# A change to a kernel

A Trainium2 kernel in raw Bass. Each change is traced through the code before it is run; then its result is given, and at the end why.

## The inputs

From the reference program:

~~~python
D_MODEL = 1024
BATCH = 1
SEQ = 256
DEPTH = 2
N_MIXERS = 3
D_FF = 2816
RMS_EPS = 1e-6
S5_WIDTH = D_MODEL
S5_GROUP = 16
S5_GROUPS = S5_WIDTH // S5_GROUP
S5_STATE = 64
S5_CHUNK = 128
S5_DT_MIN = 1e-3
S5_DT_MAX = 1e-1
SB_HEAD_DIM = 64
SB_HEADS = D_MODEL // SB_HEAD_DIM
SB_BLOCK = 128
LRU_WIDTH = D_MODEL
LRU_BLOCK_WIDTH = 256
LRU_BLOCKS = LRU_WIDTH // LRU_BLOCK_WIDTH
LRU_CONV = 4
LRU_C = 8.0
N_S5 = len(range(0, DEPTH, N_MIXERS))
N_SB = len(range(1, DEPTH, N_MIXERS))
N_LRU = len(range(2, DEPTH, N_MIXERS))
kernel_name = "hybrid_s5_stickbreak_rglru_macaron"
~~~

The reference program's inputs, by name, type and shape:

~~~text
x: float32 [1, 256, 1024]
ffn1_norm: float32 [2, 1024]
ffn1_w_in: float32 [2, 1024, 5632]
ffn1_w_out: float32 [2, 2816, 1024]
mix_norm: float32 [2, 1024]
ffn2_norm: float32 [2, 1024]
ffn2_w_in: float32 [2, 1024, 5632]
ffn2_w_out: float32 [2, 2816, 1024]
final_norm: float32 [1024]
s5_w_in: float32 [1, 1024, 1024]
s5_lam_re: float32 [1, 64, 64]
s5_lam_im: float32 [1, 64, 64]
s5_log_dt: float32 [1, 64]
s5_b_re: float32 [1, 64, 64, 16]
s5_b_im: float32 [1, 64, 64, 16]
s5_c_re: float32 [1, 64, 16, 64]
s5_c_im: float32 [1, 64, 16, 64]
s5_d: float32 [1, 1024]
s5_w_out: float32 [1, 1024, 2048]
sb_w_qkv: float32 [1, 1024, 3072]
sb_w_out: float32 [1, 1024, 1024]
lru_w_in: float32 [0, 1024, 2048]
lru_conv_w: float32 [0, 4, 1024]
lru_conv_b: float32 [0, 1024]
lru_w_a: float32 [0, 4, 256, 256]
lru_b_a: float32 [0, 4, 256]
lru_w_x: float32 [0, 4, 256, 256]
lru_b_x: float32 [0, 4, 256]
lru_lambda: float32 [0, 1024]
lru_w_out: float32 [0, 1024, 1024]
~~~

## The kernel

This version passes the check below. Parts that the changes do not touch are left out, as marked.

~~~python
import math
from contextlib import ExitStack
import concourse.bass as bass
from concourse import mybir
F32, F32R, BF16, I32 = mybir.dt.float32, mybir.dt.float32r, mybir.dt.bfloat16, mybir.dt.int32
ALU = mybir.AluOpType
ACT = mybir.ActivationFunctionType
P = 128
SEQ = 256
D = 1024
DF = 2816
KB = D // P
NF = DF // P
EPS = 1e-6
RAW = 3
RING = 4
FFN_UNITS = 3 * NF
S5_IN, S5_OUT = KB, 2 * KB
FFN_BASE = [0, FFN_UNITS + S5_IN + S5_OUT]
S5_BASE = FFN_UNITS
FFN_BASE += [FFN_BASE[1] + FFN_UNITS]
ATT_BASE = FFN_BASE[2] + FFN_UNITS
FFN_BASE += [ATT_BASE + 4 * KB]
UNITS = FFN_BASE[3] + FFN_UNITS
BODY = 4
PREP_TURNS = range(2, NF)
TURNS = (NF - 2) // BODY
WIDE_TURNS = BODY * TURNS - 1
assert (NF - 2) % BODY == 0 and (3 * BODY) % RAW == 0 and (3 * BODY) % RING == 0
STEP_ARRAYS, S5_ARRAYS = 4, 5
GROUP, STATE = 16, 64
PAIRS = 32
CH = 2 * GROUP
STEPS = 4
CHUNKS = SEQ // STEPS
QUARTERS = 4
# ... lines 37 to 43 stand in the diff
assert 2 ** len(ROTATIONS) == CHUNKS
HEAD = 64
NEG = -1e30
# ... lines 47 to 52 left out
def trunk(nc, x_in, gains, wstream, lam_re, lam_im, log_dt, b_re, b_im, c_re, c_im, skip, out):
    with ExitStack() as ctx:
        def sb(name, shape, dt=F32):
            return ctx.enter_context(nc.sbuf_tensor(name, shape, dt))
        def sem(name):
            return ctx.enter_context(nc.semaphore(name))
# ... lines 59 to 63 left out
        g_hi, g_lo = g_both[:, 0], g_both[:, 1]
        h_hi = sb("h_hi", [P, 2, SEQ], F32R)
        h_lo = sb("h_lo", [P, 2, SEQ], F32R)
        tmp = sb("tmp", [P, 2, 4, SEQ])
# ... lines 68 to 74 left out
        par = sb("par", [P, 20, PAIRS])
        par_i = sb("par_i", [P, PAIRS], I32)
        skip_col = sb("skip_col", [P, BLOCKS])
        with nc.sbuf_tensor("low_part", [P, 4096], F32) as low:
# ... lines 79 to 81 left out
        with nc.sbuf_tensor("s5_memory", [P, 26 * 1024], F32) as arena:
            pass
        state_in = [low[:, :].rearrange("p (a s) -> p a s", a=PAIRS),
                    arena[:, 0:4096].rearrange("p (a s) -> p a s", a=PAIRS)]
        toep = arena[:, 4096:8192].rearrange("p (a s) -> p a s", a=PAIRS)
        state_out = arena[:, 8192:16384].rearrange("p (r a s) -> p r a s", r=2, a=PAIRS)
        b_pow = arena[:, 16384:24576].rearrange("p (r a s) -> p r a s", r=2, a=PAIRS)
        c_zero = arena[:, 24576:26624].rearrange("p (r a s) -> p r a s", r=2, a=PAIRS)
        b_raw = arena[:, 0:1024].rearrange("p (r a h) -> p r a h", r=2, a=PAIRS)
        c_raw = arena[:, 1024:2048].rearrange("p (r a h) -> p r a h", r=2, a=PAIRS)
        dense = [arena[:, 4096 + 2048 * k:6144 + 2048 * k].rearrange("p (a j h) -> p a j h", a=PAIRS, j=STEPS)
                 for k in range(2)]
        powers = arena[:, 2048:2560].rearrange("p (w j r a) -> p w j r a", w=2, j=STEPS, r=2)
# ... lines 95 to 101 stand in the diff
        own_u = arena[:, 25600:26624].rearrange("p (k t n) -> p k t n", k=2, t=2)
        mod = tmp[:, :, :, :].rearrange("p a b t -> p (a b t)").rearrange("p (k n) -> p k n", k=4)
        v = sb("v", [P, 2, D])
# ... lines 105 to 108 left out
        sp_hi = sb("sp_hi", [P, 2, 384], F32R)
        sp_lo = sb("sp_lo", [P, 2, 384], F32R)
# ... lines 111 to 114 left out
        big = sb("big", [P, P])
        r_col = sb("r_col", [P, 2])
        ident_b = sb("ident_b", [P, P], BF16)
# ... lines 118 to 123 stand in the diff
        raw_in = [sem(f"raw_in{s}") for s in range(RAW)]
        hi_ready, lo_ready, unit_done = sem("hi_ready"), sem("lo_ready"), sem("unit_done")
        x_loaded = [sem(f"x_loaded{h}") for h in range(KB // 2)]
        first_half = [sem(f"first_half{unit}") for unit in range(2)]
        half_hi, half_lo, ones_ready = sem("half_hi"), sem("half_lo"), sem("ones_ready")
        gain_loaded, s5_loaded, steps_loaded = sem("gain_loaded"), sem("s5_loaded"), sem("steps_loaded")
        x_ready, ghi_ready, g_ready = sem("x_ready"), sem("ghi_ready"), sem("g_ready")
        sq_ready, sq_added = sem("sq_ready"), sem("sq_added")
        sum_ready, rstd_ready = sem("sum_ready"), sem("rstd_ready")
        root_ready = sem("root_ready")
        acc_ready = sem("acc_ready")
        gu_scaled, silu_ready, h_ready = sem("gu_scaled"), sem("silu_ready"), sem("h_ready")
        low_copied, gu_summed = sem("low_copied"), sem("gu_summed")
        hhi_ready, hlo_ready = sem("hhi_ready"), sem("hlo_ready")
        const_ready, eps_ready = sem("const_ready"), sem("eps_ready")
        par_ready, par_act, par_dve = sem("par_ready"), sem("par_act"), sem("par_dve")
        powers_ready, dense_ready, padded = sem("powers_ready"), sem("dense_ready"), sem("padded")
        turned, turned_read, kernels_done = sem("turned"), sem("turned_read"), sem("kernels_done")
        toep_act, toep_dve = sem("toep_act"), sem("toep_dve")
        rot_started, rot_ready = sem("rot_started"), sem("rot_ready")
        u_copied, u_moved, turned_back = sem("u_copied"), sem("u_moved"), sem("turned_back")
        rotated, unrotated, state_cleared = sem("rotated"), sem("unrotated"), sem("state_cleared")
        zeroed, skip_ready, own_done = sem("zeroed"), sem("skip_ready"), sem("own_done")
        u_ready, inflow_done, inflow_read = sem("u_ready"), sem("inflow_done"), sem("inflow_read")
        v_scanned, state_ready = sem("v_scanned"), sem("state_ready")
        y_done, z_ready, z_turned = sem("y_done"), sem("z_ready"), sem("z_turned")
        m_hi_ready, m_ready = sem("m_hi_ready"), sem("m_ready")
        sg_ready, mix_read = sem("sg_ready"), sem("mix_read")
        rcol_done, rcol_ready, v_ready = sem("rcol_done"), sem("rcol_ready"), sem("v_ready")
        att_const, qk_ready, logits_done = sem("att_const"), sem("qk_ready"), sem("logits_done")
        az_ready, ez_ready, ln_ready = sem("az_ready"), sem("ez_ready"), sem("ln_ready")
        sp_ready, arg_done = sem("sp_ready"), sem("arg_done")
        wts_ready, o_done = sem("wts_ready"), sem("o_done")
        dve_step, pool_step = sem("dve_step"), sem("pool_step")
        xg_ready, y_ready, stored = sem("xg_ready"), sem("y_ready"), sem("stored")
# ... lines 159 to 161 left out
        def turned_z(q):
            return acc[:, q, :].rearrange("p (j t c) -> p t c j", j=STEPS, t=2)
        def two_squares(p):
            return tmp[:, p % 2, 0:2, :].rearrange("p k t -> p (k t)")
# ... lines 166 to 170 left out
            return (state_in[k // 8][:, 4 * (k % 8):4 * (k % 8) + 4, :],
                    mx[:, k % 2, :].rearrange("p (a s) -> p a s", a=4))
        def out_bank(cb):
# ... lines 174 to 179 stand in the diff
        def slot(ring, unit):
            return unit % ring
        @block.sync
        def _(sp):
            def load(unit, s, turn):
                if turn is not None:
                    sp.wait_ge(lo_ready, turn)
# ... lines 187 to 190 left out
            for h in range(2):
                half = slice(D // 2 * h, D // 2 * (h + 1))
# ... lines 193 to 212 left out
            for h in range(KB // 2):
                sp.wait_ge(y_ready, h + 1)
                sp.dma_start(out[:, 2 * h:2 * h + 2, :], g_out[:, 2 * h:2 * h + 2, :]).then_inc(stored, 16)
            sp.wait_ge(stored, 16 * (KB // 2))
        @block.scalar
        def _(act):
            def split_hi(unit, s_raw, s_ring, known=None):
                act.wait_ge(raw_in[s_raw], 16 * (known if known is not None else unit // RAW + 1))
                if not isinstance(unit, int) or unit >= RING:
                    act.wait_ge(unit_done, unit - RING + 1)
                act.activation(w_hi[:, s_ring, :], raw[:, s_raw, :], ACT.Copy).then_inc(hi_ready, 1)
            def split_after(done):
                if done + RING < UNITS:
                    n = done + RING
                    split_hi(n, n % RAW, n % RING)
            def silu(n, f):
                act.wait_ge(gu_scaled, NF * n + f + 1)
# ... lines 230 to 236 stand in the diff
                    act.wait_ge(eps_ready, 1)
                else:
                    act.wait_ge(rstd_ready, n)
                act.activation(rstd[:, :], mx[:, 1, 0:SEQ], ACT.Sqrt, scale=1.0 / D,
                               bias=eps[:, :]).then_inc(root_ready, 1)
            def root_by_steps(n):
                act.wait_ge(sum_ready, n + 1)
                for j in range(STEPS):
                    rows = slice(CH * j, CH * (j + 1))
# ... lines 246 to 249 left out
            def ffn_first(n, norm_index):
                root(norm_index)
                split_after(FFN_BASE[n])
                silu(n, 0)
                round_h(n, 0)
                split_after(FFN_BASE[n] + 1)
            def ffn_second(n):
                g = gate_unit(FFN_BASE[n], 1)
                split_after(g)
                silu(n, 1)
# ... lines 260 to 291 stand in the diff
                ffn_turn(n, last)
            def scaled_block(n, d):
                if n == 0:
                    act.wait_ge(x_loaded[d // 2], 16)
                    act.wait_ge(gain_loaded, 16)
                else:
                    act.wait_ge(x_ready, KB * (n - 1) + d + 1)
                act.activation(g_hi[:, d, :], x[:, d, :], ACT.Copy,
                               scale=gain[:, n, d:d + 1]).then_inc(ghi_ready, 1)
            def squared_pair(n, p):
                two = x[:, 2 * p:2 * p + 2, :].rearrange("p k t -> p (k t)")
                if p == 0:
                    if n:
                        act.wait_ge(sum_ready, n)
                    dst = ssq[:, :]
                else:
                    if p == 3:
                        act.wait_ge(sq_added, 3 * n + 1)
                    dst = two_squares(p)
                act.activation(dst, two, ACT.Square).then_inc(sq_ready, 1)
# ... lines 312 to 315 left out
            def norm(n):
                for d in range(KB):
                    norm_block(n, d)
# ... lines 319 to 322 left out
            def s5_angles():
                pr = lambda k: par[:, k, :]
# ... lines 325 to 327 left out
            def read_turned(k):
                act.wait_ge(turned, k + 1)
                act.activation(*turned_state(k), ACT.Copy).then_inc(turned_read, 1)
            def read_kernels(half):
                act.wait_ge(zeroed, 1)
                act.wait_ge(kernels_done, half + 1)
                for a in range(2):
                    for j in range(STEPS):
                        last = act.activation(*toep_block(half, a, j), ACT.Copy)
                last.then_inc(toep_act, 1)
# ... lines 338 to 343 stand in the diff
                if 8 <= late < 16:
                    read_turned(late)
                if KERNEL_TURN < f <= KERNEL_TURN + 2:
                    read_kernels(f - KERNEL_TURN - 1)
                silu(0, f)
                split_after(g0 + 1)
                round_h(0, f)
                if 0 <= early < 8:
                    read_turned(early + 1)
                if 8 <= late < 16:
                    read_turned(late + 1)
                split_after(g0 + 2)
            def s5_mixer():
                b = S5_BASE
                def inputs(q):
                    act.wait_ge(unit_done, b + 2 * q + 2)
                    if q == 0:
                        act.wait_ge(rot_ready, 1)
                    if q >= 2:
                        act.wait_ge(u_moved, q - 1)
                    act.activation(own_u[:, q % 2].rearrange("p t (j c) -> p t c j", j=STEPS),
                                   acc[:, q, :].rearrange("p (t c j) -> p t c j", t=2, j=STEPS),
                                   ACT.Copy).then_inc(u_copied, 1)
# ... lines 367 to 383 left out
                def round_z(q):
                    act.wait_ge(z_turned, q + 1)
                    act.activation(m_hi[:, 2 * q:2 * q + 2, :].rearrange("p t (c j) -> p t c j", j=STEPS),
                                   turned_z(q), ACT.Copy).then_inc(m_hi_ready, 2)
# ... lines 388 to 395 left out
                for cb in range(KB):
# ... lines 397 to 399 left out
                    act.wait_ge(unit_done, b + KB + 2 * cb + 2)
# ... lines 401 to 404 left out
            def attention():
# ... lines 406 to 442 left out
                for cb in range(KB):
# ... lines 444 to 453 left out
                    act.activation(m_hi[:, cb, :], acc[:, cb % 2, 0:SEQ], ACT.Copy).then_inc(m_hi_ready, 1)
# ... lines 455 to 464 left out
            for h in range(2):
                half = slice(D // 2 * h, D // 2 * (h + 1))
                for unit in range(2):
                    act.wait_ge(raw_in[unit] if h else first_half[unit], 16)
                    act.activation(w_hi[:, unit, half], raw[:, unit, half],
                                   ACT.Copy).then_inc(hi_ready if h else half_hi, 1)
                    pair = 2 * h + unit
                    scaled_block(0, 2 * pair)
                    scaled_block(0, 2 * pair + 1)
                    if pair:
                        squared_pair(0, pair - 1)
            split_hi(2, 2, 2)
            act.wait_ge(steps_loaded, 16 * STEP_ARRAYS)
            act.activation(par[:, 3, :], par[:, 2, :], ACT.Exp).then_inc(par_act, 1)
            squared_pair(0, 3)
# ... lines 480 to 482 left out
            s5_angles()
            ffn_second(0)
# ... lines 485 to 494 stand in the diff
                ffn_first(n, (2, 3, 5)[n - 1])
                ffn_second(n)
# ... lines 497 to 502 stand in the diff
            last_squares()
            root(6)
        @block.vector
        def _(dve):
            count = [0]
            def step(ins):
                count[0] += 1
                ins.then_inc(dve_step, 1)
                dve.wait_ge(dve_step, count[0])
            def split_lo(n):
                dve.wait_ge(hi_ready, n + 1)
                dve.tensor_tensor(w_lo[:, n % RING, :], raw[:, n % RAW, :], w_hi[:, n % RING, :].bitcast(F32),
                                  ALU.subtract).then_inc(lo_ready, 1)
            def split_after(done):
                if done + RING < UNITS:
                    split_lo(done + RING)
            def scale_gu(m, wait_units):
                dve.wait_ge(unit_done, wait_units)
                dve.tensor_tensor(tmp[:, m, 0:2, :], gu[:, m, :].rearrange("p (r t) -> p r t", r=2),
                                  rstd[:, :].unsqueeze(1).broadcast_to([P, 2, SEQ]), ALU.mult).then_inc(gu_scaled, 1)
            def hidden_high(m, n_f):
# ... lines 524 to 537 stand in the diff
                split_after(FFN_BASE[n])
                hidden(0, NF * n + 1)
                split_after(FFN_BASE[n] + 1)
            def ffn_second(n):
                g = gate_unit(FFN_BASE[n], 1)
                split_after(g)
                scale_gu(1, g + 2)
                hidden(1, NF * n + 2)
                split_after(g + 1)
            def sum_gu(m, n_wide, n_f):
                dve.wait_ge(low_copied, n_wide)
                dve.tensor_tensor(tmp[:, m, 0:2, :], (mx, gu)[m][:, :, 0:SEQ], tmp[:, m, 2:4, :],
                                  ALU.add).then_inc(gu_summed, 1)
                dve.wait_ge(gu_summed, n_wide)
                dve.tensor_tensor(tmp[:, m, 0:2, :], tmp[:, m, 0:2, :],
                                  rstd[:, :].unsqueeze(1).broadcast_to([P, 2, SEQ]), ALU.mult).then_inc(gu_scaled, 1)
            def ffn_turn(n, i):
                base = FFN_BASE[n]
                for m in range(BODY):
# ... lines 557 to 566 stand in the diff
                            dve.wait_ge(hi_ready, 3 * BODY * i + (n0 + 1))
                            dve.tensor_tensor(w_lo[:, n0 % RING, :], raw[:, n0 % RAW, :],
                                              w_hi[:, n0 % RING, :].bitcast(F32),
                                              ALU.subtract).then_inc(lo_ready, 1)
                        if k == 1 and not last_turn(m, i):
                            hidden(m % 2, f1)
            def ffn_loop(n, first, last):
                with dve.Fori(first, last) as i:
# ... lines 575 to 580 left out
            def low_part(n, d):
                dve.wait_ge(ghi_ready, KB * n + d + 1)
                dve.scalar_tensor_tensor(g_lo[:, d, :], x[:, d, :], gain[:, n, d:d + 1], g_hi[:, d, :].bitcast(F32),
                                         ALU.mult, ALU.subtract).then_inc(g_ready, 1)
            def ffn_update(n, bank):
                if bank < 3:
                    dve.wait_ge(acc_ready, 3 * n + bank + 1)
                else:
                    dve.wait_ge(unit_done, FFN_BASE[n] + FFN_UNITS)
                two = x[:, 2 * bank:2 * bank + 2, :].rearrange("p k t -> p (k t)")
                dve.scalar_tensor_tensor(two, acc[:, bank, :], 0.5, two, ALU.mult, ALU.add).then_inc(x_ready, 2)
            def norm(n, layer):
                for bank in range(5):
                    if bank < 4:
                        ffn_update(layer, bank)
                    if bank:
                        dve.wait_ge(x_ready, KB * (n - 1) + 2 * bank)
                        low_part(n, 2 * bank - 2)
                        low_part(n, 2 * bank - 1)
            def s5_product(k):
# ... lines 601 to 615 left out
                else:
                    dve.tensor_tensor(mine, mine, other, (ALU.subtract, ALU.add)[(r + w) % 2]).then_inc(dense_ready, 1)
            def s5_rotation(k, r):
# ... lines 619 to 621 left out
                l_re, l_im = (par[:, i, :].unsqueeze(2).broadcast_to([P, PAIRS, n]) for i in ROTATIONS[k])
# ... lines 623 to 628 left out
                step(dve.tensor_tensor(rot[:, r, :, n:2 * n], t[0], t[1], (ALU.subtract, ALU.add)[r]))
# ... lines 630 to 633 left out
                    for j in range(STEPS):
                        last = dve.tensor_copy(*toep_block(half, a, j))
                last.then_inc(toep_dve, 1)
# ... lines 637 to 642 stand in the diff
                scale_gu(f % 2, g0 + 2)
                if KERNEL_TURN < f <= KERNEL_TURN + 2:
                    read_kernels(f - KERNEL_TURN - 1)
                if 0 <= f - FIRST_ROTATED < 4:
                    if f == FIRST_ROTATED:
                        dve.wait_ge(rot_started, 1)
                    s5_rotation(SMALL_ROTATIONS + (f - FIRST_ROTATED) // 2, (f - FIRST_ROTATED) % 2)
                    if f == FIRST_ROTATED + 3:
# ... lines 651 to 657 stand in the diff
                    if p > 1:
                        dve.wait_ge(sq_added, 3 * n + p - 1)
                    dve.tensor_tensor(ssq[:, :], ssq[:, :], two_squares(p), ALU.add).then_inc(sq_added, 1)
# ... lines 661 to 664 left out
            def s5_scale_u(q):
                dve.wait_ge(u_moved, q + 1)
                dve.tensor_tensor(u[:, QP * q:QP * (q + 1), :], acc[:, q, :].rearrange("p (a c) -> p a c", a=QP),
                                  rstd_step[:, :].unsqueeze(1).broadcast_to([P, QP, CHUNKS]),
# ... lines 669 to 672 left out
            def s5_scan(q):
                dve.wait_ge(inflow_done, q + 1)
                if q:
                    dve.wait_ge(state_ready, q)
                else:
                    dve.wait_ge(hlo_ready, NF)
                    dve.wait_ge(state_cleared, 1)
                flow = (gu, mx)[q % 2]
                both, cos, sin = tables(q)
                decay = rho[:, QP * q:QP * (q + 1), :].rearrange("p a c -> p (a c)")
                dve.tensor_tensor(mod[:, 0:2, :], flow[:, :, :], both, ALU.mult).then_inc(rotated, 1)
                dve.tensor_tensor(mod[:, 2, :], flow[:, 0, :], sin, ALU.mult)
                dve.tensor_tensor(mod[:, 3, :], flow[:, 1, :], cos, ALU.mult).then_inc(inflow_read, 1)
# ... lines 686 to 688 left out
                dve.tensor_tensor(mod[:, 3, :], mod[:, 3, :], mod[:, 2, :], ALU.subtract).then_inc(turned_back, 1)
# ... lines 690 to 693 left out
            def s5_state(q):
                both, cos, sin = tables(q)
                real = u[:, QP * q:QP * (q + 1), :]
                each = lambda k: mod[:, k, :].rearrange("p (a c) -> p a c", a=QP)[:, :, 0:CHUNKS - 1]
# ... lines 698 to 708 left out
                dve.tensor_tensor(state_im[:, q % 2, :, 1:CHUNKS], each(1), each(2), ALU.add).then_inc(state_ready, 1)
            def s5_low(q):
                dve.wait_ge(m_hi_ready, 2 * q + 2)
                m = (t[:, 2 * q:2 * q + 2, :].rearrange("p t (c j) -> p t c j", j=STEPS) for t in (m_lo, m_hi))
                lo, hi = m
# ... lines 714 to 716 left out
            def s5_mixer():
# ... lines 718 to 743 left out
                for cb in range(KB):
# ... lines 745 to 751 left out
                    dve.tensor_tensor(x[:, cb, :], x[:, cb, :], tmp[:, cb % 2, 3, :], ALU.add).then_inc(x_ready, 1)
# ... lines 753 to 756 left out
            def attention():
# ... lines 758 to 765 left out
                def scale_qk(cb):
                    dve.wait_ge(unit_done, b + KB + 2 * cb + 2)
# ... lines 768 to 771 left out
                def softplus(cb):
# ... lines 773 to 777 left out
                    dve.tensor_tensor(sp_lo[:, :, :], sp_[:, :, :], sp_hi[:, :, :].bitcast(F32),
                                      ALU.subtract).then_inc(sp_ready, 1)
                def low_o(cb):
                    dve.wait_ge(m_hi_ready, KB + cb + 1)
                    dve.tensor_tensor(m_lo[:, cb, :], acc[:, cb % 2, 0:SEQ], m_hi[:, cb, :].bitcast(F32),
                                      ALU.subtract).then_inc(m_ready, 1)
# ... lines 784 to 801 left out
                for cb in range(KB):
                    dve.wait_ge(unit_done, b + 3 * KB + cb + 1)
# ... lines 804 to 810 left out
            for h in range(2):
                half = slice(D // 2 * h, D // 2 * (h + 1))
                for unit in range(2):
                    dve.wait_ge(hi_ready if h else half_hi, unit + 1)
                    dve.tensor_tensor(w_lo[:, unit, half], raw[:, unit, half], w_hi[:, unit, half].bitcast(F32),
                                      ALU.subtract).then_inc(lo_ready if h else half_lo, 1)
# ... lines 817 to 821 left out
            dve.wait_ge(par_ready, 1)
            dve.reciprocal(par[:, 11, :], par[:, 18, :]).then_inc(par_dve, 1)
            ffn_second(0)
# ... lines 825 to 832 stand in the diff
                ffn_first(n, (2, 3, 5)[n - 1])
                ffn_second(n)
                ffn_loop(n, 0, TURNS - 1)
                if n < 3:
                    norm(n + 2, n)
                split_after(FFN_BASE[n] + FFN_UNITS - 2)
                split_after(FFN_BASE[n] + FFN_UNITS - 1)
                if n == 2:
                    attention()
            for bank in range(4):
                ffn_update(3, bank)
            for d in range(KB):
                dve.wait_ge(x_ready, 5 * KB + d + 1)
                dve.tensor_scalar(g_out[:, d, :], x[:, d, :], gain[:, 6, d:d + 1], None, ALU.mult).then_inc(xg_ready, 1)
# ... lines 847 to 853 left out
        def _(pe):
            def three(dst, unit_slot, cols, hi, lo, start, stop, check=False):
                a, b_ = w_hi[:, unit_slot, cols], w_lo[:, unit_slot, cols]
                pe.matmul(dst, a, hi, start=start, stop=False, skip_group_check=check)
                pe.matmul(dst, a, lo, start=False, stop=False, skip_group_check=check)
                return pe.matmul(dst, b_, hi, start=False, stop=stop, skip_group_check=check)
            def column_unit(dst, s, kbs=range(KB)):
                for kb in kbs:
                    last = three(dst, s, slice(P * kb, P * kb + P), g_hi[:, kb, :], g_lo[:, kb, :],
                                 kb == 0, kb == KB - 1)
                if kbs[-1] == KB - 1:
                    last.then_inc(unit_done, 1)
            def wide_unit(bank, s):
                for kb in range(KB):
                    cols = slice(P * kb, P * kb + P)
                    pe.matmul(bank.rearrange("p (r t) -> p r t", r=2), w_hi[:, s, cols], g_both[:, :, kb, :],
                              start=kb == 0, stop=False, skip_group_check=True)
                    last = pe.matmul(bank[:, 0:SEQ], w_lo[:, s, cols], g_hi[:, kb, :], start=False, stop=kb == KB - 1,
                                     skip_group_check=True)
                last.then_inc(unit_done, 1)
            def two_units(bank, n, ready, first, hi, lo, kbs=range(KB)):
                for kb in kbs:
                    if kb == 0:
                        pe.wait_ge(lo_ready, n + 2)
                    pe.wait_ge(ready, first + kb + 1)
                    for r in range(2):
                        mm = three(bank[:, SEQ * r:SEQ * (r + 1)], (n + r) % RING, slice(P * kb, P * kb + P),
# ... lines 881 to 892 stand in the diff
                pe.matmul(mx[:, 1, 0:SEQ], ones[:, :], ssq[:, 0:SEQ], start=True, stop=False)
                mm = pe.matmul(mx[:, 1, 0:SEQ], ones[:, :], ssq[:, SEQ:2 * SEQ], start=False, stop=True)
                mm.then_inc(sum_ready, 1)
# ... lines 896 to 904 left out
            def ffn_first(n, norm_index):
                if n:
                    pe.wait_ge(gu_scaled, NF * n)
# ... lines 908 to 914 left out
                else:
                    for pair in range(KB // 2):
                        for r in range(2):
                            pe.wait_ge(lo_ready if pair >= 2 else half_lo, r + 1)
                            for kb in (2 * pair, 2 * pair + 1):
                                pe.wait_ge(g_ready, kb + 1)
                                mm = three(gu[:, 0, SEQ * r:SEQ * (r + 1)], r, slice(P * kb, P * kb + P),
                                           g_hi[:, kb, :], g_lo[:, kb, :], kb == 0 and r == 0, kb == KB - 1,
                                           check=True)
                            if pair == KB // 2 - 1:
                                mm.then_inc(unit_done, 1)
# ... lines 926 to 928 left out
            def ffn_second(n):
                g = gate_unit(FFN_BASE[n], 1)
                if n:
                    pe.wait_ge(gu_scaled, NF * n)
# ... lines 933 to 936 left out
                pe.wait_ge(lo_ready, g + 1)
                column_unit(gu[:, 1, 0:SEQ], g % RING)
                pe.wait_ge(lo_ready, g + 2)
                column_unit(gu[:, 1, SEQ:2 * SEQ], (g + 1) % RING)
                pe.wait_ge(lo_ready, g + 3)
                pe.wait_ge(hlo_ready, NF * n + 1)
                down_unit((g + 2) % RING, 0, first=True)
            def ffn_turn(n, i):
                base = FFN_BASE[n]
                for m in range(BODY):
                    g0 = gate_unit(base, 2 + m)
# ... lines 948 to 970 stand in the diff
                    pe.wait_ge(padded, 2)
                elif k == 8:
# ... lines 973 to 975 left out
                elif k == 9:
# ... lines 977 to 983 left out
                mm.then_inc(turned, 1)
# ... lines 985 to 1003 left out
                mm.then_inc(kernels_done, 1)
            def prep_turn(f):
# ... lines 1006 to 1011 stand in the diff
                    turn(early)
                if 8 <= late < 16:
                    turn(late)
                if f == KERNEL_TURN:
                    kernels(0)
                pe.wait_ge(lo_ready, g0 + 2)
                column_unit(gu[:, f % 2, SEQ:2 * SEQ], (g0 + 1) % RING)
                if 0 <= early < 8:
                    turn(early + 1)
                if 8 <= late < 16:
# ... lines 1022 to 1030 stand in the diff
                    for j in range(STEPS):
                        dst = acc[CH * j:CH * (j + 1), q, :].rearrange("p (t i c) -> p t i c", t=2, i=4)[:, :, i, :]
                        src = own_u[:, q % 2, :, CHUNKS * j:CHUNKS * (j + 1)]
                        mm = pe.matmul(dst, ident[:, CH * i:CH * (i + 1)], src, start=True, stop=True)
                mm.then_inc(u_moved, 1)
            def s5_inflow(q):
# ... lines 1037 to 1039 left out
                bank = (gu, mx)[q % 2]
                for a in range(QP):
                    for r in range(2):
                        for g2 in range(2):
                            half = slice(STATE * g2, STATE * (g2 + 1))
# ... lines 1045 to 1073 left out
            def value_gate(cb, kbs, passes, first=False, last=False):
                n = S5_BASE + KB + 2 * cb
                for kb in kbs:
# ... lines 1077 to 1079 left out
                    if kb == kbs[0]:
                        pe.wait_ge(lo_ready if "lo*hi" in passes else hi_ready, n + 2)
                    for r in range(2):
# ... lines 1083 to 1088 left out
                        if last and kb == kbs[-1]:
                            mm.then_inc(unit_done, 1)
            def s5_mixer():
                b = S5_BASE
                def project(k, kbs=range(KB)):
                    pe.wait_ge(lo_ready, b + k + 1)
# ... lines 1095 to 1122 left out
                early, late = range(4), range(4, KB)
# ... lines 1124 to 1133 left out
                for cb in range(2, KB):
                    n = b + KB + 2 * cb
                    pe.wait_ge(mix_read, cb - 1)
                    for r in range(2):
                        pe.wait_ge(lo_ready, n + r + 1)
                        output_unit(gu[:, cb % 2, SEQ * r:SEQ * (r + 1)], (n + r) % RING)
            def output_unit(dst, s):
# ... lines 1141 to 1143 left out
                mm.then_inc(unit_done, 1)
            def attention():
                b = ATT_BASE
                for kb in range(KB):
                    pe.wait_ge(lo_ready, b + kb + 1)
# ... lines 1149 to 1160 left out
                    mm.then_inc(unit_done, 1)
# ... lines 1162 to 1168 left out
                def project(cb, r):
                    n = b + KB + 2 * cb + r
                    pe.wait_ge(lo_ready, n + 1)
# ... lines 1172 to 1218 left out
                def first_outputs(pair, kbs):
                    n = b + 3 * KB + 2 * pair
                    pe.wait_ge(lo_ready, n + 2)
# ... lines 1222 to 1224 left out
                    for kb in kbs:
                        pe.wait_ge(m_ready, KB + kb + 1)
                        for r in range(2):
                            mm = three(out_bank(2 * pair + r), (n + r) % RING, slice(P * kb, P * kb + P),
                                       m_hi[:, kb, :], m_lo[:, kb, :], kb == 0, kb == KB - 1, check=True)
                            if kb == KB - 1:
                                mm.then_inc(unit_done, 1)
# ... lines 1232 to 1258 left out
                for cb in range(4, KB):
                    n = b + 3 * KB + cb
                    pe.wait_ge(lo_ready, n + 1)
# ... lines 1262 to 1286 left out
        def _(pool):
            count = [0]
            def step(ins):
                count[0] += 1
                ins.then_inc(pool_step, 1)
                pool.wait_ge(pool_step, count[0])
            def norm(n):
                for p in range(1, KB // 2):
                    pool.wait_ge(sq_ready, 4 * n + p + 1)
                    if p > 1:
                        pool.wait_ge(sq_added, 3 * n + p - 1)
                    pool.tensor_tensor(ssq[:, :], ssq[:, :], two_squares(p), ALU.add).then_inc(sq_added, 1)
# ... lines 1299 to 1301 left out
            def s5_rates():
# ... lines 1303 to 1307 left out
                tt(par[:, 18, :], par[:, 18, :], par[:, 19, :], ALU.add).then_inc(par_ready, 1)
# ... lines 1309 to 1383 left out
            def s5_tables():
                pool.wait_ge(kernels_done, 2)
                wide = lambda k, n: par[:, k, :].unsqueeze(2).broadcast_to([P, PAIRS, n])
                step(pool.memset(rot[:, 0, :, 0:1], 1.0))
                step(pool.memset(rot[:, 1, :, 0:1], 0.0))
                for k in range(SMALL_ROTATIONS):
# ... lines 1390 to 1394 left out
                    step(pool.tensor_tensor(t[1], im, l_im, ALU.mult))
                    step(pool.tensor_tensor(rot[:, 0, :, n:2 * n], t[0], t[1], ALU.subtract))
                    step(pool.tensor_tensor(t[0], im, l_re, ALU.mult))
# ... lines 1398 to 1404 stand in the diff
            def attention_masks():
                pool.wait_ge(x_ready, 2 * KB)
                step(pool.memset(neg[:, 1, :], -1.0))
                step(pool.memset(big[:, :], 0.0))
                step(pool.affine_select(out=neg[:, 0, :], in_=neg[:, 1, :], compare_op=ALU.is_ge, fill=0.0, base=0,
# ... lines 1410 to 1433 left out
            pool.wait_ge(rot_ready, 1)
            pool.memset(state_im[:, :, :, 0:1], 0.0).then_inc(state_cleared, 1)
            norm(2)
            attention_masks()
            for n in (3, 4, 5):
                norm(n)
def lay_out(a):
# ... lines 1441 to 1443 left out
    def put(block):
        stream[at[0]] = block
        at[0] += 1
    def columns(w, c):
        put(w[:, P * c:P * (c + 1)].reshape(KB, P, P).transpose(1, 0, 2).reshape(P, D))
    def ffn(w_in, w_out):
# ... lines 1450 to 1458 stand in the diff
    for c in range(KB):
        columns(a["s5_w_out"][0], c)
        columns(a["s5_w_out"][0], KB + c)
# ... lines 1462 to 1464 left out
    for k in range(KB):
        put(qkv[P * k:P * (k + 1), 2 * D:])
# ... lines 1467 to 1507 left out
~~~

## The check

Each version is built for the chip and then run in the instruction-level simulator with its race detector on. The run must end, and the outputs must be finite and agree with the reference within bounds. A version can fail by a data race, a semaphore race, a deadlock, NaN or inf, wrong values, a read of memory that it has not written, or a refusal by the build. The simulator fills memory that was never written with NaN and refuses most reads of bytes that still belong to an earlier tile.

## Change 1, to the kernel above

~~~diff
--- before.py
+++ after.py
@@ -37,7 +37,7 @@
 QP = PAIRS // QUARTERS
 PAIR_ORDER = (0, 4, 1, 5, 2, 6, 3, 7)
 BLOCKS = PAIRS // 4
-FIRST_PRODUCT, FIRST_TURNED, KERNEL_TURN, LATE_TURNED, FIRST_ROTATED = 3, 7, 15, 18, 18
+FIRST_PRODUCT, FIRST_TURNED, KERNEL_TURN, LATE_TURNED, FIRST_ROTATED = 3, 7, 15, 18, 17
 SMALL_ROTATIONS = 4
 WARM_UP = 12
 ROTATIONS = [(0, 1), (2, 3), (4, 5), (6, 7), (8, 9), (10, 11)]
@@ -95,7 +95,6 @@
         pool_par = arena[:, 2560:2816].rearrange("p (k w r a) -> p k w r a", k=2, w=2, r=2)
         skip_diag = ssq[:, 0:BLOCKS * CH].rearrange("p (k c) -> p k c", k=BLOCKS)
         rot = arena[:, 16384:20480].rearrange("p (r a c) -> p r a c", r=2, a=PAIRS)
-        rho = arena[:, 20480:22528].rearrange("p (a c) -> p a c", a=PAIRS)
         u = arena[:, 22528:24576].rearrange("p (a c) -> p a c", a=PAIRS)
         rot_tmp = arena[:, 24576:26624].rearrange("p (r a c) -> p r a c", r=2, a=PAIRS)
         state_im = arena[:, 24576:25600].rearrange("p (k a c) -> p k a c", k=2, a=QP)
@@ -118,6 +117,7 @@
         big_b = sb("big_b", [P, P], BF16)
         squares_out = sb("squares_out", [P, KB, SEQ])
         g_out = sb("g_out", [P, KB, SEQ])
+        rho = g_out[:, :, :].rearrange("p k t -> p (k t)").rearrange("p (a c) -> p a c", a=PAIRS)
         acc = ctx.enter_context(nc.psum_tensor("acc", [P, 4, 512], F32))
         gu = ctx.enter_context(nc.psum_tensor("gu", [P, 2, 512], F32))
         mx = ctx.enter_context(nc.psum_tensor("mx", [P, 2, 512], F32))
@@ -174,6 +174,8 @@
             return (gu, mx)[cb // 2 % 2][:, cb % 2, 0:SEQ]
         def z_banks(cb):
             return acc[:, 2:4, 0:384] if cb % 2 else mx[:, :, 0:384]
+        def h_slot(m):
+            return (h_hi[:, m, :], h_lo[:, m, :]) if m < 2 else (sp_hi[:, 0, 0:SEQ], sp_lo[:, 0, 0:SEQ])
         def last_turn(m, i):
             return isinstance(i, int) and i == TURNS - 1 and m == BODY - 1
         block = ctx.enter_context(nc.Block())
@@ -230,7 +232,8 @@
                 act.activation(tmp[:, f % 2, 2, :], tmp[:, f % 2, 0, :], ACT.Silu).then_inc(silu_ready, 1)
             def round_h(n, f):
                 act.wait_ge(h_ready, NF * n + f + 1)
-                act.activation(h_hi[:, f % 2, :], tmp[:, f % 2, 3, :], ACT.Copy).then_inc(hhi_ready, 1)
+                act.activation(h_slot(2 if f == NF - 1 else f % 2)[0], tmp[:, f % 2, 3, :],
+                               ACT.Copy).then_inc(hhi_ready, 1)
             def root(n):
                 act.wait_ge(sum_ready, n + 1)
                 if n == 0:
@@ -260,32 +263,35 @@
                 round_h(n, 1)
                 split_after(g + 1)
                 split_after(g + 2)
-            def silu_and_round(m, n_f):
+            def silu_and_round(m, n_f, slot):
                 act.wait_ge(gu_scaled, n_f)
                 act.activation(tmp[:, m, 2, :], tmp[:, m, 0, :], ACT.Silu).then_inc(silu_ready, 1)
                 act.wait_ge(h_ready, n_f)
-                act.activation(h_hi[:, m, :], tmp[:, m, 3, :], ACT.Copy).then_inc(hhi_ready, 1)
+                act.activation(h_slot(slot)[0], tmp[:, m, 3, :], ACT.Copy).then_inc(hhi_ready, 1)
             def ffn_turn(n, i):
                 base = FFN_BASE[n]
                 for m in range(BODY):
                     g0 = gate_unit(base, 2 + m)
                     f0 = NF * n + 2 + m
+                    if last_turn(m, i):
+                        silu_and_round(m % 2, BODY * i + (f0 + 1), 2)
+                        split_after(3 * BODY * i + g0)
+                        split_after(3 * BODY * i + g0 + 1)
+                        continue
                     for k in range(3):
-                        if k == 1 and not last_turn(m, i):
+                        if k == 1:
                             act.wait_ge(unit_done, 3 * BODY * i + (g0 + 2))
                             act.wait_ge(hlo_ready, BODY * i + (f0 - 1))
                             act.activation(tmp[:, m % 2, 2:4, :], (mx, gu)[m % 2][:, :, SEQ:2 * SEQ],
                                            ACT.Copy).then_inc(low_copied, 1)
-                        if k == 1 and last_turn(m, i):
-                            silu_and_round(m % 2, BODY * i + (f0 + 1))
                         n0 = g0 + k + RING
                         if not isinstance(i, int) or n0 + 3 * BODY * i < UNITS:
                             act.wait_ge(raw_in[n0 % RAW], (16 * 3 * BODY // RAW) * i + 16 * (n0 // RAW + 1))
                             act.wait_ge(unit_done, 3 * BODY * i + (g0 + k + 1))
                             act.activation(w_hi[:, n0 % RING, :], raw[:, n0 % RAW, :],
                                            ACT.Copy).then_inc(hi_ready, 1)
-                        if k == 1 and not last_turn(m, i):
-                            silu_and_round(m % 2, BODY * i + (f0 + 1))
+                        if k == 1:
+                            silu_and_round(m % 2, BODY * i + (f0 + 1), m % 2)
             def ffn_loop(n, first, last):
                 with act.Fori(first, last) as i:
                     ffn_turn(n, i)
@@ -338,6 +344,14 @@
             def prep_turn(f):
                 g0 = gate_unit(FFN_BASE[0], f)
                 early, late = 2 * (f - FIRST_TURNED), 8 + 2 * (f - LATE_TURNED)
+                if f == NF - 1:
+                    read_turned(late)
+                    silu(0, f)
+                    round_h(0, f)
+                    split_after(g0)
+                    read_turned(late + 1)
+                    split_after(g0 + 1)
+                    return
                 split_after(g0)
                 if 0 <= early < 8:
                     read_turned(early)
@@ -485,10 +499,8 @@
             for f in PREP_TURNS:
                 prep_turn(f)
             act.preload_act_table(ACT.Sqrt)
-            for d in range(KB):
-                scaled_block(1, d)
-            for p in range(KB // 2):
-                squared_pair(1, p)
+            norm(1)
+            split_after(FFN_BASE[0] + FFN_UNITS - 2)
             split_after(FFN_BASE[0] + FFN_UNITS - 1)
             s5_mixer()
             for n in (1, 2, 3):
@@ -497,6 +509,7 @@
                 ffn_loop(n, 0, TURNS - 1)
                 if n < 3:
                     norm(n + 2)
+                split_after(FFN_BASE[n] + FFN_UNITS - 2)
                 split_after(FFN_BASE[n] + FFN_UNITS - 1)
                 if n == 2:
                     attention()
@@ -524,14 +537,14 @@
                 dve.wait_ge(gu_scaled, n_f)
                 dve.wait_ge(silu_ready, n_f)
                 dve.tensor_tensor(tmp[:, m, 3, :], tmp[:, m, 2, :], tmp[:, m, 1, :], ALU.mult).then_inc(h_ready, 1)
-            def hidden_low(m, n_f):
+            def hidden_low(m, n_f, slot):
+                hi, lo = h_slot(slot)
                 dve.wait_ge(h_ready, n_f)
                 dve.wait_ge(hhi_ready, n_f)
-                dve.tensor_tensor(h_lo[:, m, :], tmp[:, m, 3, :], h_hi[:, m, :].bitcast(F32),
-                                  ALU.subtract).then_inc(hlo_ready, 1)
-            def hidden(m, n_f):
+                dve.tensor_tensor(lo, tmp[:, m, 3, :], hi.bitcast(F32), ALU.subtract).then_inc(hlo_ready, 1)
+            def hidden(m, n_f, slot=None):
                 hidden_high(m, n_f)
-                hidden_low(m, n_f)
+                hidden_low(m, n_f, m if slot is None else slot)
             def ffn_first(n, norm_index):
                 root(norm_index)
                 scale_gu(0, FFN_BASE[n] + 2)
@@ -557,10 +570,10 @@
                     g0 = gate_unit(base, 2 + m)
                     f1 = BODY * i + (NF * n + 2 + m + 1)
                     for k in (-1, 0, 1):
-                        if k == 1 and last_turn(m, i):
-                            scale_gu(m % 2, 3 * BODY * i + (g0 + 2))
-                            hidden(m % 2, f1)
-                        elif k == 1:
+                        if k == 0 and last_turn(m, i):
+                            scale_gu(m % 2, 3 * BODY * i + (g0 + 1))
+                            hidden(m % 2, f1, 2)
+                        elif k == 1 and not last_turn(m, i):
                             sum_gu(m % 2, BODY * i + (WIDE_TURNS * (n - 1) + m + 1), f1)
                         n0 = g0 + k + RING
                         if not isinstance(i, int) or n0 + 3 * BODY * i < UNITS:
@@ -637,6 +650,12 @@
             def prep_turn(f):
                 g0 = gate_unit(FFN_BASE[0], f)
                 split_after(g0 - 1)
+                if f == NF - 1:
+                    scale_gu(f % 2, g0 + 1)
+                    hidden(f % 2, f + 1, 2)
+                    split_after(g0)
+                    split_after(g0 + 1)
+                    return
                 split_after(g0)
                 if 0 <= f - FIRST_PRODUCT < 12:
                     s5_product(f - FIRST_PRODUCT)
@@ -651,7 +670,7 @@
                         dve.sem_inc(rot_ready, 1)
                 hidden_high(f % 2, f + 1)
                 split_after(g0 + 1)
-                hidden_low(f % 2, f + 1)
+                hidden_low(f % 2, f + 1, f % 2)
             def add_squares(n):
                 for p in range(1, KB // 2):
                     dve.wait_ge(sq_ready, 4 * n + p + 1)
@@ -825,8 +844,8 @@
             for f in PREP_TURNS:
                 prep_turn(f)
             norm(1, 0)
+            add_squares(1)
             split_after(FFN_BASE[0] + FFN_UNITS - 2)
-            add_squares(1)
             split_after(FFN_BASE[0] + FFN_UNITS - 1)
             s5_mixer()
             for n in (1, 2, 3):
@@ -881,12 +900,13 @@
                                    hi[:, kb, :], lo[:, kb, :], kb == 0 and r == 0, kb == KB - 1, check=True)
                         if kb == KB - 1:
                             mm.then_inc(unit_done, 1)
-            def down_unit(s, m, first=False, last_block=False):
+            def down_block(d, s, m, first=False, stop=False):
+                hi, lo = h_slot(m)
+                return three(acc[:, d // 2, SEQ * (d % 2):SEQ * (d % 2 + 1)], s, slice(P * d, P * d + P),
+                             hi, lo, first, stop, check=True)
+            def down_unit(s, m, first=False):
                 for d in range(KB):
-                    mm = three(acc[:, d // 2, SEQ * (d % 2):SEQ * (d % 2 + 1)], s, slice(P * d, P * d + P),
-                               h_hi[:, m, :], h_lo[:, m, :], first and d % 2 == 0, last_block, check=True)
-                    if last_block and d % 2 and d < KB - 1:
-                        mm.then_inc(acc_ready, 1)
+                    mm = down_block(d, s, m, first=first and d % 2 == 0)
                 mm.then_inc(unit_done, 1)
             def squares(n):
                 pe.wait_ge(sq_added, 3 * (n + 1))
@@ -948,23 +968,36 @@
                     f0 = NF * n + 2 + m
                     pe.wait_ge(gu_scaled, BODY * i + (f0 - 1))
                     for r in range(2):
-                        pe.wait_ge(lo_ready, 3 * BODY * i + (g0 + r + 1))
                         if last_turn(m, i):
-                            column_unit(gu[:, m % 2, SEQ * r:SEQ * (r + 1)], (g0 + r) % RING)
+                            pe.wait_ge(lo_ready, 3 * BODY * i + (g0 + r))
+                            column_unit(gu[:, m % 2, SEQ * r:SEQ * (r + 1)], (g0 + r - 1) % RING)
                         else:
+                            pe.wait_ge(lo_ready, 3 * BODY * i + (g0 + r + 1))
                             wide_unit((mx, gu)[m % 2][:, r, :], (g0 + r) % RING)
-                    pe.wait_ge(lo_ready, 3 * BODY * i + (g0 + 3))
-                    pe.wait_ge(hlo_ready, BODY * i + f0)
-                    down_unit((g0 + 2) % RING, (m + 1) % 2)
+                    if last_turn(m, i):
+                        pe.wait_ge(lo_ready, 3 * BODY * i + (g0 + 2))
+                        down_unit((g0 + 1) % RING, m % 2)
+                    elif not last_turn(m + 1, i):
+                        pe.wait_ge(lo_ready, 3 * BODY * i + (g0 + 3))
+                        pe.wait_ge(hlo_ready, BODY * i + f0)
+                        down_unit((g0 + 2) % RING, (m + 1) % 2)
             def ffn_loop(n, first, last):
                 with pe.Fori(first, last) as i:
                     ffn_turn(n, i)
                 ffn_turn(n, last)
             def ffn_tail(n):
                 g = gate_unit(FFN_BASE[n], NF - 1)
-                pe.wait_ge(lo_ready, g + 4)
-                pe.wait_ge(hlo_ready, NF * n + NF)
-                down_unit((g + 3) % RING, (NF - 1) % 2, last_block=True)
+                for bank in range(KB // 2):
+                    for k in range(2):
+                        if bank == 0:
+                            pe.wait_ge(lo_ready, g + k + 3)
+                            pe.wait_ge(hlo_ready, NF * n + NF - 1 + k)
+                        for d in (2 * bank, 2 * bank + 1):
+                            mm = down_block(d, (g + 2 + k) % RING, 2 * k, stop=k == 1)
+                        if bank == KB // 2 - 1:
+                            mm.then_inc(unit_done, 1)
+                    if bank < KB // 2 - 1:
+                        mm.then_inc(acc_ready, 1)
             def turn(k):
                 if k == 0:
                     pe.wait_ge(const_ready, 1)
@@ -1006,6 +1039,8 @@
                 g0 = gate_unit(FFN_BASE[0], f)
                 early, late = 2 * (f - FIRST_TURNED), 8 + 2 * (f - LATE_TURNED)
                 pe.wait_ge(gu_scaled, f - 1)
+                if f == NF - 1:
+                    g0 -= 1
                 pe.wait_ge(lo_ready, g0 + 1)
                 column_unit(gu[:, f % 2, 0:SEQ], g0 % RING)
                 if 0 <= early < 8:
@@ -1022,9 +1057,11 @@
                     turn(late + 1)
                 if f == KERNEL_TURN:
                     kernels(1)
+                if f == NF - 2:
+                    return
                 pe.wait_ge(lo_ready, g0 + 3)
-                pe.wait_ge(hlo_ready, f)
-                down_unit((g0 + 2) % RING, (f + 1) % 2)
+                pe.wait_ge(hlo_ready, f - (f == NF - 1))
+                down_unit((g0 + 2) % RING, (f + (f < NF - 1)) % 2)
             def s5_move(q):
                 pe.wait_ge(u_copied, q + 1)
                 for i in range(4):
@@ -1398,7 +1435,6 @@
                     step(pool.tensor_tensor(t[1], re, l_im, ALU.mult))
                     step(pool.tensor_tensor(rot[:, 1, :, n:2 * n], t[0], t[1], ALU.add))
                 pool.sem_inc(rot_started, 1)
-                pool.wait_ge(turned, 16)
                 step(pool.tensor_scalar(rho, par[:, 19, :].unsqueeze(2).broadcast_to([P, PAIRS, CHUNKS]), 1.0, None,
                                         ALU.mult))
                 step(pool.memset(rho[:, :, 0:1], 0.0))
@@ -1450,9 +1486,11 @@
         for f in range(NF):
             columns(w_in, f)
             columns(w_in, NF + f)
-            if f:
-                put(w_out[P * (f - 1):P * f])
-        put(w_out[P * (NF - 1):])
+            if f and f != NF - 2:
+                down = f - 1 - (f == NF - 1)
+                put(w_out[P * down:P * (down + 1)])
+        for down in (NF - 2, NF - 1):
+            put(w_out[P * down:P * (down + 1)])
     ffn(a["ffn1_w_in"][0], a["ffn1_w_out"][0])
     for c in range(KB):
         columns(a["s5_w_in"][0], c)
~~~

### Trace

1. Hunks in order.
 - Constants: FIRST_ROTATED goes from 18 to 17.
 - `rho`: from arena[20480:22528] to a view of `g_out`.
 - `h_slot`: slot 2 is sp_hi/sp_lo[:, 0, 0:256].
 - ACT `round_h`, `silu_and_round`, `ffn_turn`, `prep_turn`, and the calls after the loops: last-block slot, and splits reordered.
 - DVE `hidden_low`, `hidden`, `ffn_turn`, `prep_turn`, `add_squares(1)`: the same reordering.
 - PE `down_block`, `ffn_turn`, `ffn_tail`, `prep_turn`: the last two down units go to the tail, bank by bank in acc.
 - Pool: `pool.wait_ge(turned, 16)` before rho is removed.
 - `lay_out`: weight unit order.

2. Stream order. Old units: gate f sits at 3f-1, 3f, and down f-1 at 3f+1. New: f=20 puts columns at 59, 60 and no down. f=21 puts columns at 61, 62, then down = 21-1-1 = 19 at 63. The final loop puts 20 and 21 at 64, 65. The total is 66 = FFN_UNITS. `columns(w_in, f)` keeps its pairs. Closed.

3. PE, last body turn (i=4, m=3, f=21, g0=62 with 48 included). r=0 waits lo_ready 62 and uses slot of unit 61; r=1 waits 63 and uses unit 62. Down waits 64 and uses unit 63, `m % 2` = 1, and f=19 wrote slot 1. At m=2, `elif not last_turn(m + 1, i)` skips the down. At m=3 in the Fori, last_turn is false, so the normal path runs. Indices agree.

4. Does down 19 lack an hlo wait in `ffn_turn`? The old `hlo_ready` wait went with the skipped block. DVE runs `hidden(19)` at the end of the f=19 turn, then splits 62 and 63 in the f=20 turn (n0 = 59+3, 59+4). PE holds lo_ready 64, raised by the split of unit 63, two DVE operations after hidden_low(19). The skill on PSUM says that VectorE's queue is strict FIFO and an engine-attached increment fires on completion. The Vector page adds that the pipe flush after an op is no visibility fence, but one intervening DVE op removes the same-engine stale read measured there; split 62 intervenes. No cross-engine failure follows.

5. Deadlock in the last body turn? ACT at f=20 splits 63 (needs unit 59 done), 64 (unit 60), then 65 (unit_done 62, that is unit 61). PE runs unit 61 on gu_scaled 20 and lo_ready 62, both earlier. DVE at f=21: k=-1 splits 65 after hi_ready 66; k=0 waits `3 * BODY * i + (g0 + 1)` = 63, units 61 and 62. ACT meanwhile waits gu_scaled 22 in `silu_and_round`, then splits 66 (unit_done 63) and 67 (unit_done 64, down 19). DVE splits 66 and 67 after hidden. No cycle.

6. Tail. Bank 0, k=0 waits lo_ready g+3 = 65 (unit 64) and hlo 21 (f=20, slot 0); k=1 waits 66 and hlo 22 (f=21, slot `2 * k` = 2). acc_ready is raised after k=1 of banks 0 to 2; unit_done is raised twice in bank 3, to 65 and 66. DVE's bank-3 update waits FFN_UNITS. ACT split 68 needs unit_done 65, which arrives only in bank 3, and stands after `norm`. Norm needs x_ready only, so nothing waits backwards. Closed.

7. Prep, f=21: `g0 -= 1` gives 61. PE waits lo_ready 62, runs turn(14), then 63, turn(15), then 64 and hlo 20, down slot `(f + 0) % 2` = 1. f=20 returns before its down. ACT: read_turned(14), silu, round, split 66, read_turned(15), split 67. DVE scale waits 63. After it, DVE runs norm, add_squares, then splits 68 and 69; ACT runs norm first as well. Counts match and no cycle appears.

8. FIRST_ROTATED = 17 gives rotations at f=17 to 20. DVE waits rot_started, which Pool raises after kernels_done 2 (PE, f=15) and its small rotations. The printed Pool lines wait on nothing that DVE does from f=17 on. Closed.

9. Who owns the bytes of `sp_hi`, `sp_lo` and `g_out` while FFN 0 and the S5 mixer run? `with nc.sbuf_tensor("s5_memory", ...) as arena: pass` releases 26624 floats before `v` and all later `sb` calls, so those tensors can take the arena's bytes. Attention and the output run after S5, which is what makes this safe in the old code.

10. Can `g_out` lie outside? Per-partition floats before or in the arena: x 2048, raw 3072, w_hi and w_lo 8192 (sizes from their indexing), g_both 4096, h 1024, tmp 2048, par group 680, low part 4096, arena 26624: 51880. Adding ssq 512, rstd 256, rstd_step 64, ones and ident 256, gain about 56 gives about 53024, or 212,096 bytes. The skill's SBUF page gives about 208 KiB usable, 212,992 bytes. Fewer than 1,000 bytes remain past the arena, while `g_out` needs 8192. Low's hole must be filled again, or the arena would land on `low`, which is live as state_in[0]. So, with the arena below, `g_out` overlaps the arena. Lines 105-108 and 111-114 are left out, so its exact offset is not known.

11. What is live there? 0:4096 is state_in[1], 4096:8192 toep, 8192:16384 state_out, 16384:20480 rot, 22528:24576 u, and 24576:26624 rot_tmp, later state_im and own_u. Once `b_pow` has been turned, only the abandoned 20480:22528 is spare. With v at 0, sp_hi starts at 2048 plus four unprinted tensors; attention buffers of 768 to 1024 floats put it near toep, and put `g_out` near state_out. rho written by Pool would then replace mixer operands, and the f=21 hidden block would replace toep entries copied at f=16 and 17.

12. Is that a race or wrong numbers? toep copies by ACT and DVE precede the f=21 writes by gu_scaled and h_ready order, and the mixer reads come after. state_out's preparation would precede kernels_done 2, on which Pool waits. The overwrites would mostly be ordered, with finite contents, so wrong values rank above a race. Other offsets, such as state_in[1] under read_turned, would race instead.

13. Weighing: unit order, counts and waits hold. The exposed access is `rho` in `g_out` with `sp_hi`/`sp_lo` as slot 2 during FFN 0, against arena views still in use. The space sum puts g_out inside the arena, though the unprinted sizes leave room for a layout that works. The forecast is wrong values in the S5 mixer output.

Verdict before the run: it gives wrong values (chance of passing: 36 in 100).

### Result

The version read memory that it had not written, or went out of bounds.

~~~text
RuntimeError: Attempt to read data for sbuf tensor s5_memory (id: 27) accessed memory that's potentially conflicting with
  - g_out (line 56, 
~~~

## Trying a fix

Steps 9 to 13 found it: the message names `s5_memory` read over `g_out`, now holding `rho`. `rho` returns to the arena with its wait for `turned` 16. Slot 2 likely repeats the slip in `sp_hi`/`sp_lo`; block 7 of `g_hi`/`g_lo` lies outside the arena, free after the last gates.

~~~diff
--- before.py
+++ after.py
@@ -118,5 +118,5 @@
         squares_out = sb("squares_out", [P, KB, SEQ])
         g_out = sb("g_out", [P, KB, SEQ])
-        rho = g_out[:, :, :].rearrange("p k t -> p (k t)").rearrange("p (a c) -> p a c", a=PAIRS)
+        rho = arena[:, 20480:22528].rearrange("p (a c) -> p a c", a=PAIRS)
         acc = ctx.enter_context(nc.psum_tensor("acc", [P, 4, 512], F32))
         gu = ctx.enter_context(nc.psum_tensor("gu", [P, 2, 512], F32))
@@ -176,5 +176,5 @@
             return acc[:, 2:4, 0:384] if cb % 2 else mx[:, :, 0:384]
         def h_slot(m):
-            return (h_hi[:, m, :], h_lo[:, m, :]) if m < 2 else (sp_hi[:, 0, 0:SEQ], sp_lo[:, 0, 0:SEQ])
+            return (h_hi[:, m, :], h_lo[:, m, :]) if m < 2 else (g_hi[:, KB - 1, :], g_lo[:, KB - 1, :])
         def last_turn(m, i):
             return isinstance(i, int) and i == TURNS - 1 and m == BODY - 1
@@ -1436,4 +1436,5 @@
                     step(pool.tensor_tensor(rot[:, 1, :, n:2 * n], t[0], t[1], ALU.add))
                 pool.sem_inc(rot_started, 1)
+                pool.wait_ge(turned, 16)
                 step(pool.tensor_scalar(rho, par[:, 19, :].unsqueeze(2).broadcast_to([P, PAIRS, CHUNKS]), 1.0, None,
                                         ALU.mult))
~~~

No late tensor is written while the arena is in use, and no space is added. Slot 2 is written only after both gate units of f=21, and block 7 is next scaled after `x_ready` of bank 3, which follows `FFN_UNITS`. `rot_started` still precedes the restored wait, so DVE cannot block on it. The remaining risks are a left-out reader of `g_hi` or a fault in the reordered splits that the first error hid. A pass is more likely than not. Chance of passing: 80 in 100.

The patched version passed the check.

The message names `g_out`, and the pass with `rho` back in the arena, behind its wait, bears that cause out; it was not run on a chip. The price is the early `rho`. The forecast's "DVE cannot block on it" is false: `dve.wait_ge(state_cleared, 1)` follows the restored wait through Pool's order, though no deadlock results. Whether slot 2 had to move rests on left-out offsets, that block 7 of `g_hi` and `g_lo` has no other reader then rests on left-out lines, and no run tested the move alone. "No late tensor is written" also rests on left-out lines.

## Why change 1 failed

The message decides the case: a read through `s5_memory` was refused because its bytes conflict with `g_out`, into which the change makes Pool write `rho` before the S5 mixer. An allocation's closed scope frees its bytes but does not end the use of its views. Before the change, the output buffer was written after the S5 work, so the order of use protected the views.

On a chip (not run) harm is likely: 8192 bytes per partition of arena contents are replaced before a read that wants them.

The trace in hindsight. Step 12 went wrong. Steps 9 to 11 had placed `g_out` inside the released arena, yet step 12 asked only "Is that a race or wrong numbers?" It assumed that such a read would simply return finite values. The check already said that it "refuses most reads of bytes that still belong to an earlier tile"; the read comes before any comparison of outputs, so the refusal is met first. Step 13's forecast of wrong values carries the error of step 12.

Step 11's placing of `sp_hi` "near toep" and `g_out` "near state_out" rests on unprinted sizes and no run shows it; step 12's ordering argument inherits that. The sums of step 10 recount correctly, but they omit `m_hi` and `m_lo`, whose place is not printed. The second suspected fault of step 11, the slot in `sp_hi`/`sp_lo`, is shown by no run, and the patched version moves that slot away. Step 6's "Norm needs x_ready only" is too narrow, since `squared_pair` also waits on `sum_ready` and `sq_added`; the patched version keeps that order, so the verdict does not turn on it. Step 8's "wait on nothing that DVE does from f=17 on" is too wide: the printed `pool.wait_ge(rot_ready, 1)` waits for a count that DVE raises at f=20. DVE's rotations need only `rot_started`, which Pool raises before that wait, so no cycle follows.

To carry over. When a view is moved into a tensor allocated after an earlier one's scope closed, check whether the two share bytes and whether the earlier tensor's views still read those bytes after the new write, without having written them again; if so, the simulator's ownership check, which refuses most such reads, comes before any comparison of values.
